# A change to a kernel

A Trainium2 kernel in raw Bass. Each change is traced through the code before it is run; then its result is given, and at the end why.

## The inputs

From the reference program:

~~~python
D_MODEL = 2048
BATCH = 1
SEQ = 512
DEPTH = 2
GRID_W = 64
CTX_LEN = 256
D_MIX = D_MODEL
D_CONV = D_MIX // 4
D_ATTN = D_MIX // 2
D_POOL = D_MIX // 4
N_HEADS = 8
V_DIM = D_ATTN // N_HEADS
QK_DIM = V_DIM // 2
ATTN_SCALE = QK_DIM ** -0.5
Q_BLOCK = 128
CONV_W = 3
POOL_WINDOWS = (2, 4, 8, 16)
N_POOL_GROUPS = 4
POOL_GROUP = D_POOL // N_POOL_GROUPS
ROPE_THETA = 10000.0
LN_EPS = 1e-5
RMS_EPS = 1e-5
DEEPNORM_ALPHA = (2 * DEPTH) ** 0.25
DEEPNORM_BETA = (8 * DEPTH) ** -0.25
SPLIT_SIZES = (D_CONV, D_CONV, D_CONV, D_CONV, D_ATTN, D_ATTN, D_ATTN, D_ATTN, D_POOL, D_POOL)
SPLIT_POINTS = tuple(int(s) for s in np.cumsum(SPLIT_SIZES)[:-1])
D_IN = sum(SPLIT_SIZES)
ATT_K_OFF = 4 * D_CONV + D_ATTN
ATT_V_END = 4 * D_CONV + 3 * D_ATTN
DEPTH_2 = 1
D_MIX_2 = D_MODEL
HEAD_DIM = 64
D_ATTN_2 = D_MIX_2 // 2
D_CONV_2 = D_MIX_2 - D_ATTN_2
N_Q_HEADS = D_ATTN_2 // HEAD_DIM
N_KV_HEADS = 4
GQA_GROUP = N_Q_HEADS // N_KV_HEADS
D_KV = N_KV_HEADS * HEAD_DIM
def setup_inputs(seed=0):
    out = dict(first_inputs(seed))
    for name, value in second_inputs(seed + 1).items():
        if name != "x":
            out[name + "_2"] = value
    return out
def setup_inputs(seed=0):
    import zlib
    import numpy as np
    out = dict(_drawn_inputs(seed))
    spreads = {}
    factors = {'ctx': 4.619,
     'b_mod': 6.473,
     'lam_q1': 8.0,
     'lam_k1': 8.0,
     'lam_q2': 8.0,
     'lam_k2': 8.0,
     'subln_g': 52.34,
     'pool_scale': 58.128,
     'sinks_2': 21.111,
     'rel_bias_2': 3.016}
    for name, (base, spread) in spreads.items():
        noise = np.random.default_rng([zlib.crc32(name.encode()), seed]).standard_normal(out[name].shape)
        drawn = base * np.exp(spread * noise) if base else spread * noise
        out[name] = __import__('jax').numpy.asarray(drawn.astype(out[name].dtype))
    for name, factor in factors.items():
        out[name] = (out[name] * factor).astype(out[name].dtype)
    return out
~~~

## The kernel

This version passes the check below. Parts that the changes do not touch are left out, as marked.

~~~python
import math
from contextlib import ExitStack
import numpy as np
import concourse.bass as bass
from concourse import mybir
F32 = mybir.dt.float32
F32R = mybir.dt.float32r
BF16 = mybir.dt.bfloat16
ALU = mybir.AluOpType
ACT = mybir.ActivationFunctionType
AX_X = mybir.AxisListType.X
P = 128
D = 2048
KT = D // P
SEQ, CTX = 512, 256
# ... lines 16 to 26 left out
MC = 512
# ... lines 28 to 31 left out
VECS = [("b_mod0", 48), ("b_mod1", 48), ("b_mod2", 48), ("conv_w0", 12), ("conv_w1", 12),
# ... lines 33 to 48 left out
_at = 0
for _n, _i, _t in STREAM:
    TILE0[_n] = _at
    _at += _i * _t
N_TILES = _at
# ... lines 54 to 59 stand in the diff
for _n, _i, _t in MODS:
    CHUNK0[_n] = _at
    _at += _i * _t
MOD_OF = {"cconv": ((0, 1), 32), "chead": ((0, 1), 36), "cout": ((0, 1), 44), "aconv": ((3,), 0), "ahead": ((2,), 0), "aout": ((3,), 16),
          "bconv": ((2,), 32), "bhead": ((4,), 0), "bout": ((4,), 32)}
MOD_VEC = (0, 1, 0, 1, 2)
C_ROWS = {"cconv": 64, "chead": 64, "cout": 64, "aconv": 64, "ahead": 64, "aout": 96, "bconv": 96, "bhead": 128, "bout": 128}
MOD_PARTS = 2 * MOD_TILES
MOD_LAYER = (0, 0, 1, 1, 2)
class At:
    def __init__(self, c, k=0, i=0):
        if isinstance(i, int):
            c, k, i = c + k * i, 0, 0
        self.c, self.k, self.i = c, k, i
    def __add__(self, n):
        return At(self.c + n, self.k, self.i)
    def __sub__(self, n):
        return self + -n
    @property
    def odd(self):
        assert self.k % 2 == 0
        return self.c % 2
    @property
    def half(self):
        assert self.k % 2 == 0
        return At(self.c // 2, self.k // 2, self.i)
    def times(self, n):
        return At(self.c * n, self.k * n, self.i)
    @property
    def val(self):
        return self.i * self.k + self.c if self.k else self.c
def build(nc, A, out):
    with ExitStack() as ctx:
# ... lines 93 to 97 left out
        def sem(name, credit=0):
            s = ctx.enter_context(nc.semaphore(name))
            credits[id(s)] = credit
            return s
# ... lines 102 to 104 left out
        w_hi = sb("w_hi", 2 * D, F32R)
        w_lo = sb("w_lo", 2 * D, F32R)
        h_hi = sb("h_hi", KT * SEQ, F32R)
        h_lo = sb("h_lo", KT * SEQ, F32R)
        xy = sb("xy", KT * SEQ)
# ... lines 110 to 113 left out
        ev = [sb(f"ev{n}", SEQ) for n in range(4)]
# ... lines 115 to 125 left out
        modc = sb("modc", 5 * 48)
# ... lines 127 to 133 left out
        msum = sb("msum", 2 * MOD_PARTS)
        mpair = sb("mpair", 2 * MOD_COLS)
        eps = sb("eps", 1)
        acc = [psum(f"acc{n}", 512) for n in range(2)]
        S = psum("S", 2048)
# ... lines 139 to 146 left out
        mod0_sums = [S[:, MC * n:MC * (n + 1)] for n in range(2)]
        mod0_cols = (misc, pv)
# ... lines 149 to 161 left out
        TOKENS = (slice(0, SEQ // 2), slice(SEQ // 2, SEQ))
# ... lines 163 to 172 left out
        x1_d = dram("x1_d", (P, KT, SEQ))
        x2_d = dram("x2_d", (P, KT, SEQ))
        bias_d = dram("bias_d", (16 * P * 384 + 384,))
        csil_d = dram("csil_d", (3, P, KT))
        m0_landed = [sem(f"m0_landed{n}") for n in range(4)]
# ... lines 178 to 183 stand in the diff
        tile_done = sem("tile_done", 2)
        half_done = sem("half_done", 2)
        acc_free = sem("acc_free", 2)
        mraw_landed = [sem(f"mraw_landed{n}") for n in range(2)]
        mod_used = sem("mod_used", 2)
# ... lines 189 to 204 left out
        setup_dve = sem("setup_dve")
# ... lines 206 to 210 left out
        hlo_done = sem("hlo_done", 2)
        dve_phase = sem("dve_phase")
# ... lines 213 to 274 left out
        def shown(s, n):
            n = (n if isinstance(n, At) else At(n)) + credits[id(s)]
            assert n.c > 0 or n.k, "a wait for nothing"
            return n.val
        def grant(eng, *sems):
            for s in sems:
                eng.sem_inc(s, credits[id(s)])
        def vec(name, c=0, n=1):
            a = VEC_AT[name]
            return vecs[:, bass.ds(c + a, n)]
# ... lines 285 to 291 left out
        def by_set(which):
            return (lambda k: mod(which, 1, k)), (lambda k: mod(which, 0, k))
        def ctx_tile(k):
# ... lines 295 to 308 left out
        def part(c, k, T=SEQ):
# ... lines 310 to 320 left out
        H_AT = {"c.h": 0, "c.y": 16, "a.h": 32, "a.y": 48, "kv1": 64, "b.h": 80, "b.y": 96, "g.h": 112,
# ... lines 322 to 332 left out
        def after(phase):
            return DVE_PHASES.index(phase) + 1
# ... lines 335 to 345 left out
        def _(sp):
            def load(j, src):
                sp.wait_ge(lo_done, shown(lo_done, (j - 1).times(2)))
                sp.dma_start(raw[:, j.odd * D:(j.odd + 1) * D], src).then_inc(raw_landed[j.odd], 16)
            def stream(phase, w, t0):
                n_iter, tiles = {n: (i, t) for n, i, t in STREAM}[phase]
                def body(i):
                    for p in range(tiles):
                        load(j_at(phase, i, p), w[bass.ds(i * tiles + (t0 + p), 1)])
                if n_iter == 1:
                    body(0)
                else:
# ... lines 358 to 364 stand in the diff
                if e >= M0_SLOTS:
                    sp.wait_ge(m0_used, shown(m0_used, e - M0_SLOTS + 1))
                sp.dma_start(xy[:, s * D:(s + 1) * D], A["wm0"][e:e + 1]).then_inc(m0_landed[s], 16)
            def cconv(i, first=0):
                for p in range(first, 4):
# ... lines 370 to 382 left out
            at = 0
            for phase in ("glu", "kv2", "attn2", "pw", "out2"):
                stream(phase, w2, at)
# ... lines 386 to 399 left out
        def _(pool):
            def mods(phase, i, tiles=range(MOD_TILES), per=MOD_TILES):
                sets, col = MOD_OF[phase]
                first = (3 * D // MC * MOD_LAYER[sets[0]] + col // MOD_COLS - 2 * D // MC) * MOD_TILES
                for t in tiles:
                    m = At(CHUNK0[phase] * MOD_TILES + t, per, i)
                    pool.wait_ge(mod_used, shown(mod_used, m - 1))
                    pool.sem_inc(pool_step, 1)
                    pool.dma_start(mraw[:, m.odd * MOD_KT * MC:(m.odd + 1) * MOD_KT * MC],
                                   A["wm"][bass.ds(i * per + (first + t), 1)]).then_inc(mraw_landed[m.odd], 16)
# ... lines 410 to 412 left out
            def head_step(c):
                def load_v(i, waits=True):
                    l = PASS[c] - 1
                    if waits:
                        pool.wait_ge(pv_done, shown(pv_done, At(8 * PASS[c], 1, i)))
                        pool.sem_inc(pool_step, 1)
                    pool.dma_start(vtok[:, SEQ:SEQ + CTX], v_ctx[l][bass.ds(i, 1)]).then_inc(v_ld, 16)
                def step(i, attn=True, attn2=True):
                    if c == "c":
                        mods("chead", i, range(MOD_TILES // 4), MOD_TILES // 4)
                    else:
                        mods(c + "head", i, range(2))
                        if attn:
                            pool.wait_ge(qk_ready, shown(qk_ready, At(8 * PASS[c], 1, i)))
                            pool.sem_inc(pool_step, 1)
                        pool.dma_start(k_raw, k_ctx[PASS[c] - 1][bass.ds(i, 1)]).then_inc(k_ld, 16)
                        mods(c + "head", i, range(2, MOD_TILES))
                    if c == "c":
                        pool.wait_ge(qk_ready, shown(qk_ready, At(1, 1, i)))
                        pool.sem_inc(pool_step, 1)
                        pool.dma_start(k_ctx[0][bass.ds(i, 1)], kb[:, 0:CTX]).then_inc(k_st, 16)
                        pool.wait_ge(vt_evac, shown(vt_evac, At(1, 1, i)))
                        pool.sem_inc(pool_step, 1)
# ... lines 436 to 441 left out
                if c == "a":
                    pool.wait_ge(setup_dve, shown(setup_dve, 3))
# ... lines 444 to 453 left out
            def pool_weights(l, phase):
                pool.wait_ge(dve_phase, shown(dve_phase, after(phase)))
                pool.dma_start(work[:, POOLW:POOLW + 512], A["pool_w"][l]).then_inc(pool_w_land, 16)
            def residual(c, phase, x):
                T = TOK.get(c, SEQ)
                def body(i):
                    for p in range(4):
# ... lines 461 to 465 left out
                        pool.sem_inc(pool_step, 1)
# ... lines 467 to 493 left out
            def c_row(v):
                for h in range(2):
                    row = csil_d[v:v + 1, P // 2 * h:P // 2 * (h + 1), :].rearrange("o p k -> (o p k)")
                    pool.dma_start(c_rows[v][h], row.partition_broadcast(P)).then_inc(c_land, 16)
            pool.wait_ge(setup_dve, shown(setup_dve, 1))
# ... lines 499 to 570 left out
        def _(act):
            def f(out, in_, func=ACT.Copy, **kw):
                return nc.scalar.activation(out, in_, func, **kw)
            def hi(j, halves=(0, 1)):
                if 0 in halves:
                    act.wait_ge(raw_landed[j.odd], shown(raw_landed[j.odd], j.half.times(16) + 16))
                for h in halves:
                    used = (half_done, tile_done)[h]
                    act.wait_ge(used, shown(used, j - 1))
                    s = slice(j.odd * D + h * D // 2, j.odd * D + (h + 1) * D // 2)
                    f(w_hi[:, s], raw[:, s]).then_inc(hi_done, 1)
# ... lines 582 to 586 left out
            def modulate_pair(c, src, T, scale, bias, i, normed=None, to=whole):
                for s in range(2):
                    k = i * 2 + s
                    if normed is not None:
                        act.wait_ge(n_ready, shown(n_ready, At(normed + s + 1, 2, i)))
                    if s == 0 or normed is not None:
                        act.wait_ge(hlo_done, shown(hlo_done, At(H_AT[c] + s - 1, 2, i)))
                        f(to[s][:, 0:T], src(k), ACT.Identity, scale=scale(k), bias=bias(k))
                    f(inputs(c, h_hi, k), src(k), ACT.Identity, scale=scale(k), bias=bias(k)).then_inc(hhi_done, 1)
            def modulate(c, src, T, scale, bias, first=0, last=KT, normed=None, to=whole):
                loop(act, first // 2, last // 2, lambda i: modulate_pair(c, src, T, scale, bias, i, normed, to))
# ... lines 598 to 633 left out
            def heads(c):
# ... lines 635 to 720 left out
                act.wait_ge(dve_phase, shown(dve_phase, after(c + "conv")))
# ... lines 722 to 735 left out
            def pool_tile(c, t):
# ... lines 737 to 740 left out
                act.wait_ge(tile_done, shown(tile_done, j + 1))
# ... lines 742 to 747 left out
            def pooling(c):
                for t in range(4, 8):
                    hi(j_at(c + "pool", 0, t) + 1)
                    if c == "c":
                        if t == 4:
                            act.wait_ge(dve_phase, shown(dve_phase, after("chead")))
                        for k in range(4 * (t - 4), 4 * (t - 3)):
# ... lines 755 to 758 left out
                            f(inputs("c.y", h_hi, k), part(c, k, CTX)).then_inc(hhi_done, 1)
                    if c != "c" and t == 7:
                        act.wait_ge(dve_phase, shown(dve_phase, after(c + "head")))
                        act.wait_ge(half_done, shown(half_done, j_at(c + "pool", 0, t) + 1))
# ... lines 763 to 765 left out
            def project_out(c, phase, which):
                T = TOK.get(c, SEQ)
                def body(i):
                    for p in range(4):
# ... lines 770 to 772 left out
                        act.wait_ge(tile_done, shown(tile_done, j + 1))
                        f(ev[p][:, 0:T], acc[a.odd][:, 0:T], scale=mod(which, 2, i * 4 + p)).then_inc(acc_free, 1)
# ... lines 775 to 777 left out
                def deviation_squares(i, tiles=range(4)):
                    for p in tiles:
# ... lines 780 to 788 left out
                        if ends_a:
                            act.wait_ge(x_land, shown(x_land, 8 * KT + 16))
                            act.wait_ge(half_done, shown(half_done, j + 1))
# ... lines 792 to 807 left out
            def inverse_deviation(c, to=t2):
# ... lines 809 to 811 left out
                f(to[:], t2[:], ACT.Exp, scale=-0.5).then_inc(ln_sd, 1)
            def squares_to_add(c, T, g, base=0):
                to = norm_buffers(c)[3]
                act.wait_ge(sq_added, shown(sq_added, At(D_AT[c], 4, g)))
                for n in range(4):
                    act.wait_ge(d_ready, shown(d_ready, At(D_AT[c] + n + 1, 4, g)))
                    f(to[n][:, 0:T], part(c, base + g * 4 + n, T), ACT.Square).then_inc(sq_ready, 1)
# ... lines 819 to 824 left out
            def norm_affine(c, T, layer, first=0, last=KT):
                def body(i):
                    act.wait_ge(n_ready, shown(n_ready, At(LN_AT[c] + 1, 1, i)))
                    f(part(c, i, T), part(c, i, T), ACT.Identity, scale=vec(f"ln_g{layer}", i),
                      bias=vec(f"ln_b{layer}", i)).then_inc(x_ready, 1)
                loop(act, first, last, body)
            grant(act, acc_free, exp_done, at_evac, var_ready, vt_evac, t2_evac)
            act.wait_ge(vecs_land, shown(vecs_land, 16))
# ... lines 833 to 847 stand in the diff
                if c == "a":
                    act.wait_ge(x_land, shown(x_land, 8 * KT))
                    hi(At(TILE0["aconv"] + 1))
                    act.wait_ge(tile_done, shown(tile_done, TILE0["aconv"]))
                    act.wait_ge(r_done, shown(r_done, 16))
                    modulate("a.h", late_x, SEQ, *by_set(0), KT // 2, KT)
                if c == "b":
                    hi(At(TILE0["bconv"] + 1))
                    act.wait_ge(tile_done, shown(tile_done, TILE0["bconv"]))
                    modulate("b.h", early_x, SEQ, *by_set(2), KT // 2, KT)
# ... lines 858 to 860 left out
                if c != "c":
                    act.wait_ge(tile_done, shown(tile_done, TILE0[c + "out"]))
                    split_y(c, T, 8, 12)
                    act.wait_ge(dve_phase, shown(dve_phase, after(c + "pool")))
                    split_y(c, T, 12)
                project_out(c, c + "out", which)
                if c == "a":
                    hi(At(TILE0["kv1"] + 1), (1,))
                    for n in range(2, KT // 2):
                        modulate_pair("kv1", ctx_tile, CTX, *by_set(3), n, to=whole_early)
                    def kv1(i, first=False, early=False):
                        for p in range(2):
# ... lines 873 to 881 left out
                            act.wait_ge(tile_done, shown(tile_done, j + 1))
                            f((ev[2], kb)[p][:, 0:CTX], acc[a.odd][:, 0:CTX]).then_inc(acc_free, 1)
# ... lines 884 to 890 left out
                    act.wait_ge(dve_phase, shown(dve_phase, after("aout")))
# ... lines 892 to 903 left out
            act.wait_ge(tile_done, shown(tile_done, TILE0["glu"]))
            modulate("g.h", lambda i: tile(xy, i, SEQ), SEQ, lambda k: vec("c0", k), lambda k: vec("c1", k),
                     normed=LN_AT["b"], to=whole_glu)
            def glu(i, first=False):
                for p in range(6):
# ... lines 909 to 915 left out
                    act.wait_ge(tile_done, shown(tile_done, j + 1))
# ... lines 917 to 931 left out
            for p in range(4):
# ... lines 933 to 938 left out
                act.wait_ge(tile_done, shown(tile_done, j + 1))
                f((k2[:, 0:512], k2[:, 512:1024], ev[3][:], ev[1][:])[p], acc[a.odd][:, :]).then_inc(acc_free, 1)
# ... lines 941 to 949 left out
            def gate_half(i):
                j, a = j_at("attn2", i, 1), a_at("attn2", i, 1)
                act.wait_ge(gate_used, shown(gate_used, At(24, 1, i)))
                act.wait_ge(tile_done, shown(tile_done, j + 1))
                half_and_tanh(acc[a.odd][:, :], ev[3][:], evt[:]).then_inc(acc_free, 1)
            def pw_input(k):
                act.wait_ge(half_done, shown(half_done, j_at("attn2", 7, 1) + 1))
                f(tile(h_hi, 8 + k, SEQ), tile(xy, 8 + k, SEQ)).then_inc(hhi_done, 1)
            def attn2(i, proj=True, attn=True, silu=False, gate=True):
                for p in range(2):
# ... lines 960 to 988 left out
                    if proj and p == 0:
                        act.wait_ge(tile_done, shown(tile_done, j + 1))
                        f(qb[:], acc[a.odd][:, :], scale=QK ** -0.5).then_inc(acc_free, 1)
# ... lines 992 to 1002 left out
            def pw(i):
                for t in range(2):
                    j = j_at("pw", i, t)
                    hi(j + 1)
                    for s in range(2):
                        m = 2 * t + s
                        a = a_at("pw", i, m)
                        act.wait_ge(dve_phase, shown(dve_phase, after("attn2")))
                        act.wait_ge(ypw_done, shown(ypw_done, At(m - 1, 4, i)))
                        if s == 0:
                            act.wait_ge(half_done, shown(half_done, j + 1))
                        else:
                            act.wait_ge(tile_done, shown(tile_done, j + 1))
                        f(ev[s][:], acc[a.odd][:, :], ACT.Identity,
                          bias=vec("b_pw", i * 4 + m)).then_inc(acc_free, 1)
                for s in range(4):
                    f(tile(h_hi, i * 4 + s, SEQ), tile(xy, i * 4 + s, SEQ)).then_inc(hhi_done, 1)
            loop(act, 0, 2, pw)
            act.wait_ge(dve_phase, shown(dve_phase, after("pw")))
            act.wait_ge(tile_done, shown(tile_done, TILE0["out2"]))
# ... lines 1023 to 1025 left out
            for k in (6, 7):
                act.wait_ge(old_ready, shown(old_ready, 8 * ST_NO["g"] + k + 1))
                act.wait_ge(ssq_added, shown(ssq_added, 16 * ST_NO["g"] + k + 3))
                f(ev[(k + 6) % 4][:], tile(xy, k, SEQ), ACT.Square).then_inc(ssq_ready, 1)
            def new_square(h, m):
# ... lines 1031 to 1033 left out
                f(ev[n % 4][:, TOKENS[h]], tile(xy, 14 + m, SEQ)[:, TOKENS[h]], ACT.Square).then_inc(ssq_ready, 1)
# ... lines 1035 to 1039 left out
            def last_affine(h, first, last):
                for k in range(first, last):
                    x = tile(xy, k, SEQ)[:, TOKENS[h]]
                    act.wait_ge(n_ready, shown(n_ready, LN_AT["g"] + KT * h + k + 1))
                    f(x, x, ACT.Identity, scale=vec("ln_g2", k), bias=vec("ln_b2", k)).then_inc(x_ready, 1)
# ... lines 1045 to 1053 left out
        def _(pe):
            mm = nc.tensor.matmul
            def product(o, j, ks, w_k0=0, split_before=None, beside=None, at=0, beside_n=3, stride=None):
                for n, k in enumerate(ks):
                    if (w_k0 + n) % (KT // 2) == 0:
                        pe.wait_ge(lo_done, shown(lo_done, j.times(2) + (1 + (w_k0 + n) // (KT // 2))))
                    if beside is not None and n == beside_n:
                        beside()
                    if split_before is not None:
                        pe.wait_ge(hlo_done, shown(hlo_done, split_before + k + 1))
                    w = slice(j.odd * D + (w_k0 + n) * P, j.odd * D + (w_k0 + n + 1) * P)
                    T = o.shape[1]
                    x = slice(k * (stride or T) + at, k * (stride or T) + at + T)
                    mm(o, w_hi[:, w], h_hi[:, x], start=n == 0, stop=False)
                    mm(o, w_hi[:, w], h_lo[:, x], start=False, stop=False)
                    last = mm(o, w_lo[:, w], h_hi[:, x], start=False, stop=n == len(ks) - 1)
                    if w_k0 + n == KT // 2 - 1:
                        last.then_inc(half_done, 1)
                return last
            UPPER_FIRST = [*range(KT // 2, KT), *range(KT // 2)]
            def weight_tile(j, a, T, h, first=False, beside=None, at=0, beside_n=3, ks=range(KT)):
# ... lines 1075 to 1099 stand in the diff
                    if k == lag:
                        pe.wait_ge(acc_free, shown(acc_free, a))
# ... lines 1102 to 1123 stand in the diff
                        if ctx_norm == 1 and p == 0:
                            added_squares_sum("c", CTX)
                body(0, first=True)
                if c == "a":
                    body(1, ctx_norm=1)
# ... lines 1129 to 1131 left out
            def heads(c):
# ... lines 1133 to 1137 left out
                def scores(i, qt):
# ... lines 1139 to 1142 left out
                    if ctx_keys:
                        pe.wait_ge(at_evac, shown(at_evac, n))
                        qs = slice(P * qt, P * (qt + 1))
# ... lines 1146 to 1179 left out
                def mean_squares(i, osq):
                    pe.wait_ge(osq_done, shown(osq_done, At(h0, 1, i)))
                    mm(misc[:, 0:T], ones[:], osq[:, 0:T], start=True, stop=True).then_inc(ms_done, 1)
# ... lines 1183 to 1207 left out
                def step(i, proj=True, attn=True, norm=True, norm2=True):
# ... lines 1209 to 1223 left out
                    for p in range(4):
                        at, n = (phase, i) if proj else (c + "pool", 0)
# ... lines 1226 to 1292 left out
            def last_deviation_sums(h):
                pe.wait_ge(dsum_ready, shown(dsum_ready, ST_NO["g"] + h + 1))
                mm(last_sums[h][0], ones[:], t1[:, TOKENS[h]], start=True, stop=True).then_inc(stat_done, 1)
                pe.wait_ge(ssum_ready, shown(ssum_ready, ST_NO["g"] + h + 1))
                mm(last_sums[h][1], ones[:], ssq[:, TOKENS[h]], start=True, stop=True).then_inc(stat_done, 1)
            def deviation_sums(c):
                pe.wait_ge(dsum_ready, shown(dsum_ready, ST_NO[c] + 1))
                mm(stats[0], ones[:], t1[:], start=True, stop=True).then_inc(stat_done, 1)
                pe.wait_ge(ssum_ready, shown(ssum_ready, ST_NO[c] + 1))
                mm(stats[1], ones[:], ssq, start=True, stop=True).then_inc(stat_done, 1)
            def mean(c, T):
                pe.wait_ge(rsum_ready, shown(rsum_ready, LN_NO[c] + 1))
                mm(pv[:, 0:T], ones[:], t1[:, 0:T], start=True, stop=True).then_inc(mean_done, 1)
            def added_squares_sum(c, T):
                _, squares, bank, _ = norm_buffers(c)
                pe.wait_ge(sqsum_ready, shown(sqsum_ready, SQ_AT[c] + 1))
                mm(bank[:, 0:T], ones[:], squares[:, 0:T], start=True, stop=True).then_inc(sq_used, 1)
            grant(pe, half_done, tile_done, s_ready, t_done, pv_done, vt_done, sq_used, pv2_done)
            pe.wait_ge(setup_dve, shown(setup_dve, 1))
            for e in range(M0_STEPS):
                mod0_step(e, e % M0_SLOTS)
                if e == M0_SLOTS:
# ... lines 1315 to 1323 stand in the diff
                pooling(c)
                project_out(c, c + "out")
                if c == "c":
                    mean(c, CTX)
                if c == "a":
                    def kv1(i, first=False):
                        if first:
                            first_pair(j_at("kv1", i, 0), a_at("kv1", i, 0), CTX, H_AT["kv1"], at=UPPER)
                            deviation_sums("a")
                        else:
                            for p in range(2):
                                weight_tile(j_at("kv1", i, p), a_at("kv1", i, p), CTX, H_AT["kv1"], at=UPPER)
# ... lines 1336 to 1342 left out
            h2 = H_AT["g.h"]
# ... lines 1344 to 1406 left out
            def attn2_end():
# ... lines 1408 to 1415 left out
                product(acc[a.odd][:, :], j, UPPER_FIRST,
                        beside=beside_gate, beside_n=4).then_inc(tile_done, 1)
# ... lines 1418 to 1423 left out
            def pw(i):
                for t in range(2):
                    j = j_at("pw", i, t)
                    for s in range(2):
# ... lines 1428 to 1430 left out
                        if s == 1:
                            last.then_inc(tile_done, 1)
# ... lines 1433 to 1435 left out
        def _(dve):
            tt, ts, stt = nc.vector.tensor_tensor, nc.vector.tensor_scalar, nc.vector.scalar_tensor_tensor
            phases_done = [0]
            def phase_done(name):
                dve.drain()
                dve.sem_inc(dve_phase, 1)
                assert DVE_PHASES[phases_done[0]] == name, name
                phases_done[0] += 1
            def lo(j, halves=(0, 1)):
                for h in halves:
                    dve.wait_ge(hi_done, shown(hi_done, j.times(2) + (h + 1)))
                    s = slice(j.odd * D + h * D // 2, j.odd * D + (h + 1) * D // 2)
                    tt(w_lo[:, s], raw[:, s], w_hi[:, s].bitcast(F32), ALU.subtract).then_inc(lo_done, 1)
# ... lines 1449 to 1453 left out
            def modulated(c, T, i, to=whole):
                for s in range(2):
                    dve.wait_ge(hhi_done, shown(hhi_done, At(H_AT[c] + s + 1, 2, i)))
                    tt(inputs(c, h_lo, i * 2 + s), to[s][:, 0:T], inputs(c, h_hi, i * 2 + s).bitcast(F32),
                       ALU.subtract).then_inc(hlo_done, 1)
            def modulate_pair(c, src, T, scale, bias, i, to=whole):
                dve.drain()
                k = i * 2 + 1
                ts(to[1][:, 0:T], src(k), scale(k), bias(k), ALU.mult, ALU.add)
                dve.drain()
                modulated(c, T, i, to)
            def modulate(c, src, T, scale, bias, first=0, last=KT):
                loop(dve, first // 2, last // 2, lambda i: modulate_pair(c, src, T, scale, bias, i))
# ... lines 1467 to 1474 left out
            def mod_tiles(phase, i, tiles):
                sets, _ = MOD_OF[phase]
                for t in tiles:
# ... lines 1478 to 1484 left out
                    def add(v, q, n, to):
                        at = MOD_PARTS * v + t * D // 2 // n + q
# ... lines 1487 to 1515 left out
            def one_plus(sets, ks=(0, KT)):
                dve.drain()
                for w in sets:
                    s = modc[:, 48 * w + 16 + ks[0]:48 * w + 16 + ks[1]]
                    ts(s, s, 1.0, None, ALU.add)
                dve.drain()
# ... lines 1522 to 1763 left out
            def project_out(c, phase, alpha, which=None):
# ... lines 1765 to 1820 left out
                def last_tiles():
# ... lines 1822 to 1829 left out
                    def evacuated(h, m):
# ... lines 1831 to 1833 left out
                        stt(new, acc[a.odd][:, cols], mod(which, 2, 14 + m), x, ALU.mult, ALU.add).then_inc(part_out, 1)
                        dve.drain()
                        tt(t1[:, cols], t1[:, cols], new, ALU.add)
                    def squares(h):
                        dve.drain()
                        dve.sem_inc(dsum_ready, 1)
# ... lines 1840 to 1842 left out
                        dve.sem_inc(ssum_ready, 1)
                    def variance(h):
# ... lines 1845 to 1848 left out
                        dve.sem_inc(last_rest_ready, 1)
# ... lines 1850 to 1876 left out
                    for k in range(DVE_LAST, KT):
                        x = part(c, k)[:, TOKENS[1]]
                        ts(x, x, vec("ln_g2", k), vec("ln_b2", k), ALU.mult, ALU.add).then_inc(dve_out, 1)
                if c == "c":
# ... lines 1881 to 1883 left out
                    dve.sem_inc(rsum_ready, 1)
                else:
                    loop(dve, 0, 2, body)
                    dve.drain()
                    dve.sem_inc(rsum_ready, 1)
# ... lines 1889 to 1895 left out
                    dve.sem_inc(dsum_ready, 1)
# ... lines 1897 to 1900 left out
                    dve.sem_inc(ssum_ready, 1)
                phase_done(phase)
            def finish_stats(c):
# ... lines 1904 to 1909 left out
                stt(t2[:], stats[1], 1.0 / D, t2[:], ALU.mult, ALU.subtract).then_inc(dev_ready, 1)
# ... lines 1911 to 1947 left out
            grant(dve, lo_done, hlo_done, sq_added, ssq_added, mod_used, conv_done, qk_ready, gate_used, y_done, r_done, b_used,
                  u2_ready, ypw_done, pool_done, y2_done, gs_done)
            dve.wait_ge(vecs_land, shown(vecs_land, 16))
            dve.wait_ge(setup_act, shown(setup_act, 1))
            stt(t2[:, 0:48], t1[:, 0:48], 1.0, vec("c0", 0, 48), ALU.add, ALU.mult)
            dve.drain()
            ts(csil[:], t2[:, 0:48], 0.5, None, ALU.mult)
            ts(csil0.rearrange("p (k n) -> p n k", n=32)[:, 0:2, :],
# ... lines 1956 to 1967 stand in the diff
            tt(t1p, pairs[:, :, 0, :], pairs[:, :, 1, :], ALU.mult)
            dve.drain()
            nc.vector.tensor_reduce(small[:, 0:4], t1p, AX_X, ALU.add).then_inc(setup_dve, 1)
            dve.wait_ge(setup_act, shown(setup_act, 2))
            for l in range(DEPTH):
                tt(lam[:, l:l + 1], small[:, 5 + 2 * l:6 + 2 * l], small[:, 4 + 2 * l:5 + 2 * l], ALU.subtract)
                s = vec(f"subln{l}")
                ts(s, s, 1.0 - LAM_INIT[l], None, ALU.mult)
            dve.drain()
            for l in range(DEPTH):
                ts(lam[:, l:l + 1], lam[:, l:l + 1], -LAM_INIT[l], None, ALU.add)
            for name in ("cln_g", "cln_b"):
                s = vec(name, 0, 8)
# ... lines 1981 to 1994 stand in the diff
                    dve.wait_ge(x_land, shown(x_land, 8 * KT))
                    lo(At(TILE0["aconv"] + 1))
                    modulate("a.h", late_x, SEQ, *by_set(0), KT // 2, KT)
                    less_mean("c", CTX, KT)
                    nc.vector.memset(norm_buffers("c")[1], 0.0)
                if c == "b":
                    lo(At(TILE0["bconv"] + 1))
                    modulate("b.h", early_x, SEQ, *by_set(2), KT // 2, KT)
# ... lines 2003 to 2011 left out
                if c == "a":
                    for n in range(2, KT // 2):
                        modulate_pair("kv1", ctx_tile, CTX, *by_set(3), n, to=whole_early)
# ... lines 2015 to 2036 left out
                if c == "b":
# ... lines 2038 to 2040 left out
                    dve.sem_inc(rest_ready, 1)
                    dve.wait_ge(stat_done, shown(stat_done, 2 * ST_NO["b"] + 2))
                    dve.wait_ge(mean_sq, shown(mean_sq, 1))
                    stt(t2[:], stats[1], 1.0 / D, t2[:], ALU.mult, ALU.subtract).then_inc(dev_ready, 1)
# ... lines 2045 to 2085 left out
            def glu(i, first=False):
                for ch in range(2):
# ... lines 2088 to 2094 left out
                    stt(work[:, TAPS - 1:TAPS - 1 + SEQ], evt[:], 1.0, ev[0][:], ALU.add, ALU.mult).then_inc(conv_done, 1)
# ... lines 2096 to 2104 left out
            dve.sem_inc(rsum_ready, 1)
            def cln_squares():
# ... lines 2107 to 2113 left out
                dve.sem_inc(sqsum_ready, 1)
                dve.wait_ge(vt_evac, shown(vt_evac, VT0["kv2"] + 2))
                phase_done("kv2")
            def conv_silu(i):
                for s in range(2):
                    dve.wait_ge(th_done, shown(th_done, At(s - 1, 2, i)))
                    u = tile(xy, i * 2 + (6 + s), SEQ)
                    stt(u, ev[2 * s][:], 1.0, u, ALU.add, ALU.mult).then_inc(u2_ready, 1)
            def gate2(i):
                dve.wait_ge(acc_free, shown(acc_free, a_at("attn2", i, 1) + 1))
                stt(tile(xy, i, SEQ), evt[:], 1.0, ev[3][:], ALU.add, ALU.mult).then_inc(gate_used, 1)
            def attn2(i, proj=True, attn=True, silu=False, gate=True):
# ... lines 2126 to 2168 left out
                if not proj:
                    for k in range(8):
                        dve.wait_ge(hhi_done, shown(hhi_done, H_AT["pw"] + k + 1))
                        tt(tile(h_lo, 8 + k, SEQ), tile(xy, 8 + k, SEQ), tile(h_hi, 8 + k, SEQ).bitcast(F32),
                           ALU.subtract).then_inc(hlo_done, 1)
# ... lines 2174 to 2209 left out
def edge_table():
    T = 64
    out = np.zeros((4, 16), np.float32)
    for g, w in enumerate(WINDOWS):
        for e in range(16):
            t = e if e < 8 else T - 16 + e
            lo, hi = max(t - w // 2, 0), min(t + w - w // 2, T)
# ... lines 2217 to 2229 left out
def kernel(x, c, ctx, c_ctx, w_mod, b_mod, w_in, conv_w, lam_q1, lam_k1, lam_q2, lam_k2, subln_g,
# ... lines 2231 to 2257 left out
    weave = lambda *a: np.stack(a, axis=1).reshape(-1, P, D)
    pw = tiles(np.asarray(w_pw_2)[0]).reshape(4, 2, P, D // 2).transpose(0, 2, 1, 3).reshape(4, P, D)
    wo2 = np.asarray(w_out_2)[0]
    wo2 = np.concatenate([wo2[:1024][head_cols], wo2[1024:]], axis=0)
    w_in, w_out = np.asarray(w_in), np.asarray(w_out)
    conv_w, ln_g, ln_b = np.asarray(conv_w), np.asarray(ln_g), np.asarray(ln_b)
    b_mod, pool_scale, subln_g = np.asarray(b_mod), np.asarray(pool_scale), np.asarray(subln_g)
    lams = [np.asarray(a) for a in (lam_q1, lam_k1, lam_q2, lam_k2)]
    vec = {"b_mod0": cols(b_mod[0]), "b_mod1": cols(b_mod[1]), "b_mod2": cols(b_ada_2),
# ... lines 2267 to 2271 left out
           "dw": np.asarray(conv_w_2)[0].reshape(TAPS, 8, P).transpose(2, 1, 0).reshape(P, 8 * TAPS),
           "dw_b": cols(conv_b_2), "cln_g": cols(conv_ln_g_2), "cln_b": cols(conv_ln_b_2), "b_pw": cols(b_pw_2),
           "c0": cols(c), "c1": cols(c_ctx), "c2": cols(c_2)}
    onehot, bar = distance_tables()
    wo0 = tiles(w_out[0])
    wo0[-1] = np.roll(wo0[-1], D // 2, axis=1)
    arrays = {
# ... lines 2279 to 2285 stand in the diff
        "vecs": np.concatenate([vec[n] for n, _ in VECS], axis=1),
        "lam": np.stack([lams[2 * a + s][l] for l in range(DEPTH) for a in range(2) for s in range(2)]).reshape(512),
        "sinks": np.asarray(sinks_2)[0][heads2],
        "rel_bias": np.asarray(rel_bias_2)[:, heads2],
        "pool_w": np.asarray(pool_w).transpose(0, 2, 1, 3).reshape(DEPTH, P, 512),
# ... lines 2291 to 2295 left out
    aps = {n[3:]: nc.dram_tensor(n, a.shape, F32, kind="ExternalInput").ap() for n, a in arrays.items()}
# ... lines 2297 to 2300 left out
    return np.ascontiguousarray(y.transpose(1, 0, 2).reshape(D, SEQ).T)[None]
~~~

## The check

Each version is built for the chip and then run in the instruction-level simulator with its race detector on. The run must end, and the outputs must be finite and agree with the reference within bounds. A version can fail by a data race, a semaphore race, a deadlock, NaN or inf, wrong values, a read of memory that it has not written, or a refusal by the build. The simulator fills memory that was never written with NaN and refuses most reads of bytes that still belong to an earlier tile.

## Change 1, to the kernel above

~~~diff
--- before.py
+++ after.py
@@ -54,6 +54,7 @@
 MODS = [("cconv", 1, 1), ("chead", 2, 1), ("cout", 1, 1), ("aconv", 4, 1), ("ahead", 8, 1), ("aout", 4, 1), ("bconv", 4, 1), ("bhead", 8, 1),
         ("bout", 4, 1)]
 M0_SLOTS = 4
+M0_GROUPS = 8
 M0_STEPS = 2 * KT
 CHUNK0 = {}
 _at = 0
@@ -178,6 +179,8 @@
         m0_used = sem("m0_used")
         m0_row = sem("m0_row")
         m0_cols = sem("m0_cols")
+        m0_sum = sem("m0_sum")
+        m0_mod = sem("m0_mod")
         raw_landed = [sem(f"raw_landed{n}") for n in range(2)]
         hi_done = sem("hi_done")
         lo_done = sem("lo_done", 4)
@@ -358,7 +361,7 @@
                     loop(sp, 0, n_iter, body)
             w0, w1, w2 = A["w0"], A["w1"], A["w2"]
             for e in range(M0_STEPS):
-                if e == M0_STEPS - 8:
+                if e == M0_SLOTS:
                     for p in range(2):
                         load(j_at("cconv", 0, p), w0[p:p + 1])
                 s = e % M0_SLOTS
@@ -833,15 +836,18 @@
             f(t1[:, 0:48], vec("c0", 0, 48), ACT.Tanh, scale=0.5).then_inc(setup_act, 1)
             act.wait_ge(setup_dve, shown(setup_dve, 2))
             f(small[:, 4:8], small[:, 0:4], ACT.Exp).then_inc(setup_act, 1)
-            act.wait_ge(m0_used, shown(m0_used, KT))
-            f(ev[0][:], mod0_sums[0]).then_inc(m0_row, 1)
             hi(At(0))
-            act.wait_ge(m0_used, shown(m0_used, 2 * KT))
-            f(ev[1][:], mod0_sums[1]).then_inc(m0_row, 1)
-            act.wait_ge(dve_phase, shown(dve_phase, after("setup")))
+            hi(At(1))
             act.wait_ge(late_consts, shown(late_consts, 32))
-            hi(At(1))
-            modulate("c.h", ctx_tile, CTX, *by_set(1))
+            for g in range(M0_GROUPS):
+                act.wait_ge(m0_used, shown(m0_used, 4 * (g + 1)))
+                if g >= 2:
+                    act.wait_ge(m0_cols, shown(m0_cols, g - 1))
+                f(ev[g % 2][:], mod0_sums[g % 2]).then_inc(m0_row, 1)
+                if g % 2:
+                    act.wait_ge(m0_mod, shown(m0_mod, g // 2 + 1))
+                    for i in range(g - 1, g + 1):
+                        modulate_pair("c.h", ctx_tile, CTX, *by_set(1), i)
             for c, layer, l in (("c", 0, 0), ("a", 0, 0), ("b", 2, 1)):
                 T = TOK[c]
                 which = {"c": 1, "a": 0, "b": 2}[c]
@@ -1075,25 +1081,31 @@
                 pe.wait_ge(acc_free, shown(acc_free, a - 1))
                 product(acc[a.odd][:, 0:T], j, ks, split_before=h if first else None,
                         beside=beside, at=at, beside_n=beside_n).then_inc(tile_done, 1)
+            def pair_block(o, j, h, t, k, at=0):
+                T, jt = o[t].shape[1], j + t
+                if k % (KT // 2) == 0:
+                    pe.wait_ge(lo_done, shown(lo_done, jt.times(2) + (1 + k // (KT // 2))))
+                if t == 0:
+                    pe.wait_ge(hlo_done, shown(hlo_done, h + k + 1))
+                w = slice(jt.odd * D + k * P, jt.odd * D + (k + 1) * P)
+                x = slice(k * T + at, (k + 1) * T + at)
+                mm(o[t], w_hi[:, w], h_hi[:, x], start=k == 0, stop=False)
+                mm(o[t], w_hi[:, w], h_lo[:, x], start=False, stop=False)
+                last = mm(o[t], w_lo[:, w], h_hi[:, x], start=False, stop=k == KT - 1)
+                if k == KT // 2 - 1:
+                    last.then_inc(half_done, 1)
+                if k == KT - 1:
+                    last.then_inc(tile_done, 1)
+            def first_context_blocks(k):
+                o = (acc[0][:, 0:CTX], acc[1][:, 0:CTX])
+                for t in range(2):
+                    pair_block(o, At(0), H_AT["c.h"], t, k)
             def first_pair(j, a, T, h, at=0):
                 lag = KT // 4
                 o = (acc[a.odd][:, 0:T], acc[1 - a.odd][:, 0:T])
                 pe.wait_ge(acc_free, shown(acc_free, a - 1))
                 def block(t, k):
-                    jt = j + t
-                    if k % (KT // 2) == 0:
-                        pe.wait_ge(lo_done, shown(lo_done, jt.times(2) + (1 + k // (KT // 2))))
-                    if t == 0:
-                        pe.wait_ge(hlo_done, shown(hlo_done, h + k + 1))
-                    w = slice(jt.odd * D + k * P, jt.odd * D + (k + 1) * P)
-                    x = slice(k * T + at, (k + 1) * T + at)
-                    mm(o[t], w_hi[:, w], h_hi[:, x], start=k == 0, stop=False)
-                    mm(o[t], w_hi[:, w], h_lo[:, x], start=False, stop=False)
-                    last = mm(o[t], w_lo[:, w], h_hi[:, x], start=False, stop=k == KT - 1)
-                    if k == KT // 2 - 1:
-                        last.then_inc(half_done, 1)
-                    if k == KT - 1:
-                        last.then_inc(tile_done, 1)
+                    pair_block(o, j, h, t, k, at)
                 for k in range(KT + lag):
                     if k < KT:
                         block(0, k)
@@ -1102,22 +1114,28 @@
                     if k >= lag:
                         block(1, k - lag)
             def mod0_step(e, slot):
-                n, k = e // KT, e % KT
+                g, part_k = e // 4, e % 4
                 pe.wait_ge(m0_landed[slot], shown(m0_landed[slot], 16 * (e // M0_SLOTS + 1)))
-                to = mod0_sums[n]
+                if g >= 2 and part_k == 0:
+                    pe.wait_ge(m0_row, shown(m0_row, g - 1))
+                to = mod0_sums[g % 2]
                 for q in range(4):
+                    k = 4 * part_k + q
                     last = mm(to[32 * q:32 * (q + 1), :], csil0[:, 32 * k:32 * (k + 1)],
-                              xy[:, slot * D + MC * q:slot * D + MC * (q + 1)], start=k == 0, stop=k == KT - 1)
+                              xy[:, slot * D + MC * q:slot * D + MC * (q + 1)], start=part_k == 0, stop=part_k == 3)
                 last.then_inc(m0_used, 1)
-            def mod0_transposes(n, to, row):
-                pe.wait_ge(m0_row, shown(m0_row, n + 1))
+            def mod0_transposes(g):
+                to, row = mod0_cols[g % 2], ev[g % 2]
+                pe.wait_ge(m0_row, shown(m0_row, g + 1))
+                if g >= 2:
+                    pe.wait_ge(m0_sum, shown(m0_sum, g - 1))
                 for s in range(MOD_COLS):
                     last = nc.tensor.transpose(to[:, P * s:P * (s + 1)], row[:, P * s:P * (s + 1)], ident[:])
                 last.then_inc(m0_cols, 1)
             def conv(c):
                 phase = c + "conv"
                 def body(g, ctx_norm=None, first=False):
-                    if first:
+                    if first and c != "c":
                         first_pair(j_at(phase, g, 0), a_at(phase, g, 0), TOK[c], H_AT[c + ".h"])
                     for p in range(2 if first else 0, 4):
                         weight_tile(j_at(phase, g, p), a_at(phase, g, p), TOK[c], H_AT[c + ".h"])
@@ -1315,9 +1333,15 @@
                     pe.wait_ge(consts, shown(consts, 6 * 16))
                     mm(acc[0][0:16, 0:384], ev[3][0:32, 0:16], ev[3][0:32, 16:400], start=True, stop=True)\
                         .then_inc(setup_pe, 1)
-                if e == KT + 3:
-                    mod0_transposes(0, mod0_cols[0], ev[0])
-            mod0_transposes(1, mod0_cols[1], ev[1])
+                if e >= 4 and e % 4 == 0:
+                    mod0_transposes(e // 4 - 1)
+                if e >= 10 and e % 8 in (2, 3, 4, 5):
+                    if e == 10:
+                        pe.wait_ge(setup_dve, shown(setup_dve, 3))
+                    first_context_blocks((e - 10) // 8 * 4 + e % 8 - 2)
+            mod0_transposes(M0_GROUPS - 1)
+            for k in range(KT - 4, KT):
+                first_context_blocks(k)
             for c in "cab":
                 conv(c)
                 heads(c)
@@ -1956,12 +1980,17 @@
                t2[:, 0:2 * KT].rearrange("p (n k) -> p n k", n=2), 0.5, None, ALU.mult)
             dve.drain()
             dve.sem_inc(setup_dve, 1)
-            def mod0_add(n, what):
-                dve.wait_ge(m0_cols, shown(m0_cols, n + 1))
+            def mod0_add(g):
+                Q, what, part_sums = g // 2, 1 - g % 2, msum[:, 8 * (g % 2):8 * (g % 2 + 1)]
+                dve.wait_ge(m0_cols, shown(m0_cols, g + 1))
+                nc.vector.tensor_reduce(part_sums.rearrange("p (s w) -> p s w", w=2),
+                                        mod0_cols[g % 2].rearrange("p (s q n) -> p s n q", s=4, q=4)[:, :, 0:2, :],
+                                        AX_X, ALU.add).then_inc(m0_sum, 1)
+                dve.drain()
                 for w in range(2):
-                    tt(modc[:, 48 * w + 16 * what:48 * w + 16 * (what + 1)].rearrange("p (q s) -> p q s", q=4),
-                       mod0_cols[n].rearrange("p (s q n) -> p q s n", s=4, q=4)[:, :, :, w],
-                       vec("b_mod0", 16 * what, KT).rearrange("p (q s) -> p q s", q=4), ALU.add)
+                    to = modc[:, 48 * w + 16 * what + 4 * Q:48 * w + 16 * what + 4 * (Q + 1)]
+                    stt(to, part_sums.rearrange("p (s w) -> p w s", w=2)[:, w, :], float(what),
+                        vec("b_mod0", 16 * what + 4 * Q, 4), ALU.add, ALU.add)
             dve.wait_ge(consts, shown(consts, 6 * 16))
             pairs = ev[2][:, :].rearrange("p (a s d) -> p a s d", s=2, d=QK)
             t1p = t1[:, 0:256].rearrange("p (a d) -> p a d", d=QK)
@@ -1981,14 +2010,18 @@
                 ts(s, s, 0.5, None, ALU.mult)
             dve.wait_ge(setup_pe, shown(setup_pe, 1))
             tt(bias_row[:], bias_row[:], acc[0][0:16, 0:384], ALU.add).then_inc(setup_dve, 1)
-            mod0_add(0, 1)
-            one_plus((0, 1))
             lo(At(0))
-            mod0_add(1, 0)
-            phase_done("setup")
+            lo(At(1))
             dve.wait_ge(late_consts, shown(late_consts, 32))
-            lo(At(1))
-            modulate("c.h", ctx_tile, CTX, *by_set(1))
+            for g in range(M0_GROUPS):
+                mod0_add(g)
+                if g % 2:
+                    dve.drain()
+                    dve.sem_inc(m0_mod, 1)
+                    if g == M0_GROUPS - 1:
+                        phase_done("setup")
+                    for i in range(g - 1, g + 1):
+                        modulate_pair("c.h", ctx_tile, CTX, *by_set(1), i)
             for c, l in (("c", 0), ("a", 0), ("b", 1)):
                 T = TOK[c]
                 if c == "a":
@@ -2279,7 +2312,7 @@
         "w0": np.concatenate([by_group(tiles(w_in[0])), wo0]),
         "w1": np.concatenate([by_group(tiles(w_in[1])), tiles(w_out[1])]),
         "w2": np.concatenate([weave(ga, gb, gc), tiles(k2), tiles(v2), weave(q2, g2), pw, tiles(wo2)]),
-        "wm0": np.asarray(w_mod)[0].reshape(KT, P, 3, D).transpose(2, 0, 1, 3)[[1, 0]].reshape(2 * KT, P, D),
+        "wm0": np.asarray(w_mod)[0].reshape(4, 4, P, 3, 4, MC)[:, :, :, 1::-1].transpose(4, 3, 0, 2, 1, 5).reshape(2 * KT, P, D),
         "wm": np.concatenate([mod_weight(np.asarray(w_mod)[0][:, 2 * D:]), mod_weight(w_mod[1]),
                               mod_weight(np.asarray(w_ada_2)[0])]),
         "xT": tokens(x), "ctxT": tokens(ctx),
~~~

### Trace

1. Hunks in order.
 - Constants: `M0_GROUPS = 8`. New semaphores `m0_sum`, `m0_mod`.
 - SP: weight tiles 0 and 1 load at e=4 instead of e=24.
 - ACT: `hi(0)`, `hi(1)` and the `late_consts` wait come first, then eight row copies into `ev[g % 2]` with c.h pairs between. The waits on `dve_phase` "setup" and `m0_used` 16/32 go.
 - PE: `block` becomes `pair_block`. `first_context_blocks` writes `acc[0]`, `acc[1]`. `mod0_step` and `mod0_transposes` work by group, in S banks and misc/pv. The first pair is dropped from `conv("c")`.
 - DVE: `mod0_add` reduces into `msum`, adds into `modc`, and absorbs `one_plus`. c.h pairs are interleaved.
 - Host: `wm0` is re-laid.

2. Host layout. `reshape(4, 4, P, 3, 4, MC)` gives axes a, b, p, what, Q, m, with contraction tile 4a+b. `1::-1` keeps what=1, then 0. The transpose gives row e = 8Q + 4w + a and columns 512b + m. PE uses `g, part_k = e // 4, e % 4`, so g = 2Q + w, part_k = a, and `k = 4 * part_k + q` meets columns `MC * q`. For e=13: g=3, a=1, q=2, k=6; Q=1, what=0. This agrees with `Q, what = g // 2, 1 - g % 2`.

3. Partial sums. Quadrant q accumulates k = q, 4+q, 8+q, 12+q, with `start=part_k == 0`. The Trainium skill's PSUM page limits a start's clearing to the bank and the quadrants written, so the four open groups in one bank, each in its own quadrant, do not clear one another. After transposition, column 128s + 32q + n holds quadrant q, set n. The view `p s n q` limited to n 0:2 reduces over q to [P,4,2], 8 columns. The `stt` takes [P,4] for set w and adds `float(what)` and bias columns 16·what+4Q..+3. The 1.0 replaces the removed `one_plus((0, 1))`.

4. New operands. The reduce has one fp32 PSUM input and an SBUF output; the `stt` operands are all SBUF with an immediate. `msum` is `2 * MOD_PARTS` = 4·MOD_TILES wide. A mod tile spans MOD_KT·MC columns, and `MOD_TILES // 4` needs at least four tiles, so at least 16 columns exist. `dve.drain()` separates the reduce from its readers. The half reused two groups later has the next group's drain between.

5. Can a sums bank be restarted before ACT has read it? At e=8, g=2 waits `m0_row` 1, the copy of group 0. At e=28, g=7 waits 6, which is group 5's copy of the same bank. For the row buffers, ACT at g=2 waits `m0_cols` 1 and at g=7 waits 6. For misc/pv, `mod0_transposes(2)` waits `m0_sum` 1, the reduction of group 0; g=7 waits 6. All three reuse chains have the correct distance of two.

6. Start-up. SP reaches e=4 and loads tiles 0 and 1; their `lo_done` thresholds are -2+4=2 and 0+4=4, met by DVE's grant of 4. ACT's `hi` calls need those loads and granted credits. PE e=4 runs step 4, the setup product into `acc[0]`, then `mod0_transposes(0)`, which waits `m0_row` 1. ACT needs `m0_used` 4, set at e=3. DVE passes `setup_pe` 1, both `lo` calls, then `m0_cols` 1. No printed line closes a circle here.

7. A middle trip. At e=8 PE transposes group 1; DVE adds it and raises `m0_mod` to 1; ACT, waiting there after its second row, modulates pairs 0 and 1. At e=10 the block index is 0, then 1, 2, 3 at e=11..13, needing `hlo_done` H_AT+1..4. Those come from ACT and DVE alone, without later PE work. At e=12 transposes(2) need `m0_row` 3, which ACT gives after pairs 0 and 1 and `m0_used` 12 (e=11). PE at e=11 needs only hlo 2. Does ACT pair 1 hang? Its threshold is 2·1-1+2=3, met by the first DVE result.

8. The last trip. e=18..21 give k=4..7, e=26..29 give 8..11, each after its odd group's transposes at e=16 and 24. After the loop, transposes(7) precede k=12..15. Q=3 supplies `modc` columns 12..15 for pairs 6 and 7. All sixteen k occur once for each t.

9. Accumulators. `acc[0]` was read by DVE in the bias addition; the PE wait for `setup_dve` 3 at e=10 lies after that read's increment. The omitted `acc_free` waits were credit waits for a=0 (1 and 2 of a grant of 2). Interleaved mod0 products use `S`, transposes misc/pv, so starts do not clear the accumulators' banks. `half_done` rises twice at k=7 and `tile_done` twice at k=15, tile 0 before tile 1. `body(0, first=True)` for "c" skips `first_pair` and continues at p=2, so counts are preserved.

10. Removed ACT wait on phase "setup". `m0_mod` is raised after `dve.drain()`, and the first raise already follows every earlier DVE setup write; later raises cover each four-column modulation group. ACT reads `modc` columns 4Q.. while DVE writes other columns. `phase_done("setup")` still precedes the last two pairs.

11. Weights. Could `hi(1)`/`lo(1)` overwrite something live? `raw` tile 1 was already filled before the mod0 loop ended in the earlier order. Who owns `csil0`, and whether it shares storage with `w_hi`, `w_lo` or `h_hi`, is in lines left out.

12. Interleaving makes `to=whole` live beside `ev[0]` and `ev[1]`. If `whole` shared those, ACT or DVE would overwrite rows. Its definition is left out. The issuer of `late_consts` is left out too; an issue behind phase "setup" or behind SP's whole mod0 loop would now close a cycle. Neither can be asserted from printed lines.

13. Weighing: the arithmetic, counts, double buffers and waits all close. The riskiest printed access is PE's early write of `acc[0]`, closed by `pe.wait_ge(setup_dve, shown(setup_dve, 3))`. Hidden aliasing of `whole` or `csil0`, and the hidden source of `late_consts`, keep real doubt. The forecast is a pass.

Verdict before the run: it passes the check (chance of passing: 69 in 100).

### Result

The version passed the check. It also gave the right result on a Trainium2 chip.

## Why change 1 passed

A near version failed with a data race:

~~~text
RaceCondition: Single-core race (core 0)
WRITE(msum) without proper synchronization with prior op READ(msum) which is DVE instruction #23, but this WRITE is only synchronized with DVE instructions through #22.
Prior Instruction I-17349 : DVE TensorScalarPtr out=[dt.float32@modc_set+16:[[240, 128], [1, 4]]] in=[dt.float32@msum_set:[[32, 128], [2, 4]], 1, dt.float32@vecs_set+16:[[602, 128], [1, 4]]] op0=AluOpType.add reverse0=False op1=AluOpType.add reverse1=False apply_transpose=False is_tensor_scalar_addr=False is_scalar_tensor_tensor=True is_tensor_tensor_scan=False negate_second_output=False 
[cut]
~~~

From that version to this one:

~~~diff
--- before.py
+++ after.py
@@ -1982,7 +1982,7 @@
             dve.sem_inc(setup_dve, 1)
             def mod0_add(g):
-                Q, what = g // 2, 1 - g % 2
+                Q, what, part_sums = g // 2, 1 - g % 2, msum[:, 8 * (g % 2):8 * (g % 2 + 1)]
                 dve.wait_ge(m0_cols, shown(m0_cols, g + 1))
-                nc.vector.tensor_reduce(msum[:, 0:8].rearrange("p (s w) -> p s w", w=2),
+                nc.vector.tensor_reduce(part_sums.rearrange("p (s w) -> p s w", w=2),
                                         mod0_cols[g % 2].rearrange("p (s q n) -> p s n q", s=4, q=4)[:, :, 0:2, :],
                                         AX_X, ALU.add).then_inc(m0_sum, 1)
@@ -1990,5 +1990,5 @@
                 for w in range(2):
                     to = modc[:, 48 * w + 16 * what + 4 * Q:48 * w + 16 * what + 4 * (Q + 1)]
-                    stt(to, msum[:, 0:8].rearrange("p (s w) -> p w s", w=2)[:, w, :], float(what),
+                    stt(to, part_sums.rearrange("p (s w) -> p w s", w=2)[:, w, :], float(what),
                         vec("b_mod0", 16 * what + 4 * Q, 4), ALU.add, ALU.add)
             dve.wait_ge(consts, shown(consts, 6 * 16))
~~~

The easiest place to break is `msum` between two groups. In `mod0_add`, `dve.drain()` stands between the reduce and the two `stt` reads. After an even group nothing drains before the next group's reduce, because the drain in the loop sits under `if g % 2`.

The near version put every group in `msum[:, 0:8]`. Its message names the earlier read, I-17349: output `modc_set+16`, four columns, so Q=0, `what`=1, w=0, which is group 0. The write is not named; likely it is group 1's `tensor_reduce`. The message calls it synchronized with DVE only through #22, while the read is #23, so program order on the engine did not count.

This version's `part_sums = msum[:, 8 * (g % 2):8 * (g % 2 + 1)]` gives group 1 columns 8 to 15. Group 2 reuses 0 to 7 only after group 1's drain inside `mod0_add`; group 3 reuses 8 to 15 after the odd-group drain and group 2's own.

That an overwrite must be synchronized with an earlier DVE read comes from the message; that a drain between them is enough comes from the version that passed. The Trainium skill's VectorE page measures only stale reads after writes on one engine, and no chip run of the near version is shown, so whether it does harm there is open.

The trace in hindsight. The forecast was right. Step 4 decided it: "The half reused two groups later has the next group's drain between." It closes the place where the near version raced, although step 13 named `acc[0]` as the riskiest access instead.

Recounting: e=13 gives g=3 and k=6 at q=2; group 7 waits for 6, group 5's increment; blocks 0 to 3 fall at e=10 to 13. The message's `msum` row of 32 agrees with step 4's "at least 16 columns".

Steps 11 and 12 rested on left-out lines: the storage of `csil0`, that of `whole`, and the source of `late_consts`. The simulator pass shows no race or deadlock from them there, and the correct chip result shows no visible harm from them on that run.

To carry over. When a loop reuses a small SBUF scratch on VectorE, check each trip's first write against the last earlier read of the same bytes, and find a covering wait or an explicit drain between them. A drain between the write and the reads of one trip does not order the next trip's overwrite; alternating halves lets that same drain serve.
